# A change to a kernel

A Trainium2 kernel in raw Bass. Each change is traced through the code before it is run; then its result is given, and at the end why.

## The inputs

From the reference program:

~~~python
D_MODEL = 1024
BATCH = 1
SEQ = 1024
DEPTH = 1
DEC_BATCH = 8
DEC_SEQ = 4
PAST_LEN = 2048
PAGE_SIZE = 128
HEAD_DIM = 64
A_HEADS = 8
A_WIDTH = A_HEADS * HEAD_DIM
B_HEADS = 8
B_KV_HEADS = 2
B_GROUP = B_HEADS // B_KV_HEADS
B_WIDTH = B_HEADS * HEAD_DIM
B_KV_WIDTH = B_KV_HEADS * HEAD_DIM
MIX_WIDTH = A_WIDTH + B_WIDTH
DECAY_LORA = 64
ICLR_LORA = 64
GATE_LORA = 128
SHIFT_W = 3 * A_WIDTH + DECAY_LORA + ICLR_LORA + GATE_LORA
IN_W = SHIFT_W + B_WIDTH + 2 * B_KV_WIDTH
WINDOW = 128
ATTN_BLOCK = 128
N_GROUPS = 4
EXPERTS_PER_GROUP = 4
N_EXPERTS = N_GROUPS * EXPERTS_PER_GROUP
TOP_K_INNER = 2
EXPERT_FF = 512
MOE_BLOCK = 128
RMS_EPS = 1e-6
LNX_EPS = 64e-5
DECAY_OFFSET = 0.5
kernel_name = "hymba_rwkv7_swa_sink_hiermoe_step"
~~~

The reference program's inputs, by name, type and shape:

~~~text
x_prompt: float32 [1, 1024, 1024]
x_sample: float32 [8, 4, 1024]
state_rwkv: float32 [1, 8, 8, 64, 64]
state_shift: float32 [1, 8, 1792]
cache_win_k: float32 [1, 8, 128, 2, 64]
cache_win_v: float32 [1, 8, 128, 2, 64]
norm_mix_g: float32 [1, 1024]
w_in: float32 [1, 1024, 2560]
mu_shift: float32 [1, 1792]
w_decay0: float32 [1, 512]
w_decay_up: float32 [1, 64, 512]
w_iclr0: float32 [1, 512]
w_iclr_up: float32 [1, 64, 512]
w_gate_up: float32 [1, 128, 512]
k_k: float32 [1, 512]
k_a: float32 [1, 512]
r_k: float32 [1, 8, 64]
lnx_g: float32 [1, 512]
lnx_b: float32 [1, 512]
attn_sink: float32 [1, 8]
attn_norm_g: float32 [1, 512]
w_out: float32 [1, 1024, 1024]
norm_ffn_g: float32 [1, 1024]
w_route_group: float32 [1, 1024, 4]
b_route_group: float32 [1, 4]
w_route_expert: float32 [1, 1024, 16]
b_route_expert: float32 [1, 16]
w_exp_gate: float32 [1, 16, 1024, 512]
w_exp_up: float32 [1, 16, 1024, 512]
w_exp_down: float32 [1, 16, 512, 1024]
norm_final_g: float32 [1024]
~~~

## The kernel

This version passes the check below. Parts that the changes do not touch are left out, as marked.

~~~python
import numpy as np
import concourse.bass as bass
from concourse import mybir
from contextlib import ExitStack
F32 = mybir.dt.float32
I32 = mybir.dt.int32
U8 = mybir.dt.uint8
ALU = mybir.AluOpType
ACT = mybir.ActivationFunctionType
AX = mybir.AxisListType
P = 128
D = 1024
KB = D // P
SEQ = 1024
DB, DT = 8, 4
NS = DB * DT
TOK = SEQ + NS
HD = 64
# ... lines 19 to 26 left out
NE = NG * EPG
FF = 512
HP = AH // 2
NT = SEQ // P
# ... lines 31 to 34 left out
NTT = NT + 1
CAP = 160
ROUNDS = -(-TOK // CAP)
LV = 6
CH = 64
NC = SEQ // CH
NB_ = 2
JB = NT // NB_
DECAY = float(np.exp(-0.5))
# ... lines 44 to 50 left out
SEMS = """consts vecs_in lora_in shift_in pad_zero x0 x1 x2 x3 sumsq ms_ok std_ok h_ok hT_ps hT_ok vec_ps vec_ok w0 w1 w2 p_ps p_ok
# ... lines 52 to 56 left out
sa_pe sa_act sa_dve r_dve r_act r_pe
sv_out sv_in st_in pool sr_ok sy_out sy_in st_out ys_ps ys_ok
ln_ok fs_pe fs_dve fs_act f_mean f_yc f_sq f_var f_std f_gate f_sc f_mx wo_in x2_in g_in g_ps g_x2 g_lg
h2o0 h2o1 hot hot_ps i_ok n_rounds
xa_ps xa_ok xb_ps xb_ok gu_ps sl_ok ac_ok ya_ps yo_act yo_dve yst0 yst1 round_done passed s_ok dve_r xg0 xg1
fin """
def constants():
    i = np.arange(P)
    ident = np.eye(P)
    head_ones = (i[:, None] // HD == i[None, :] // HD) * 1.0
    strict = (i[:, None] < i[None, :]) * 1.0
    r, k = i % CH, np.arange(CH)
    m64 = np.concatenate([r[:, None] < k[None, :], r[:, None] <= k[None, :]], axis=1) * 1.0
    eye64 = np.tile(np.eye(HD), (2, 1))
    ones = np.ones((P, P))
    iota = np.tile(np.arange(CAP), (P, 1))
    tile_ = np.arange(NT + 1)
    tokid = i[:, None] + P * tile_[None, :]
    table = np.concatenate([ident, head_ones, head_ones / HD, strict, m64, eye64, ones, iota, tokid, tokid < TOK, -(TOK + i[:, None]), -4 * (TOK + P + i[:, None] % 32), i[:, None] // 32], axis=1)
    levels = []
    for lv in range(LV):
        m = 1 << lv
        low = (k[:, None] // (2 * m) == k[None, :] // (2 * m)) & (k[:, None] % (2 * m) >= m) & (k[None, :] % (2 * m) < m)
        levels += [np.tile(low, (2, 1)), np.tile(low.T, (2, 1))]
    level = np.concatenate(levels, axis=1).astype(np.float32)
    slopes = 2.0 ** (-8.0 * np.arange(1, BH + 1) / BH)
    j = np.arange(2 * P)
    dist = i[:, None] + P - j[None, :]
    ok = (dist >= 0) & (dist < WIN)
    bias = np.stack([np.where(ok, -s * dist, -1e30) for s in slopes], axis=1)
    g, b, t = i // NS, i % NS // DT, i % DT
    j = np.arange(WIN)
    dist = t[:, None] + WIN - j[None, :]
    old = np.where(dist < WIN, dist, -1)
    jb, jt = np.arange(NS) // DT, np.arange(NS) % DT
# ... lines 92 to 98 stand in the diff
VECS = ["norm_mix_g", "mu_shift", "w_decay0", "w_iclr0", "k_k", "k_a", "r_k", "lnx_g", "lnx_b", "attn_norm_g"]
VEC_ROWS = [8, 14, 4, 4, 4, 4, 4, 4, 4, 4]
def program(nc, i, o):
    ctx = ExitStack()
    with ctx:
# ... lines 104 to 107 left out
        table = sb("table", [P, sum(TABLE_W.values())])
        at, T = 0, {}
        for n in TABLE:
            T[n] = table[:, at:at + TABLE_W[n]]
            at += TABLE_W[n]
        ident = T["ident"]
        level = sb("level", [P, 2 * LV * CH], U8)
        vecs = sb("vecs", [P, sum(VEC_ROWS)])
        at, V = 0, {}
# ... lines 117 to 128 left out
        def part(at, n):
            assert at + n <= ARENA, (at, n)
            return arena[:, at:at + n]
# ... lines 132 to 137 left out
        T0 = WR0 + 3 * D
        KN0 = T0 + 5 * W1
        SH0 = KN0 + 9 * W1
        wr = part(WR0, 3 * D).rearrange("p (s b c) -> p s b c", s=3, b=KB)
        xt = part(T0, 4 * D).rearrange("p (s d) -> p s d", s=4)
        sqj = part(T0 + 4 * D, D)
# ... lines 144 to 157 left out
        NU = BKV * NT
# ... lines 159 to 162 left out
        vtok = part(A0, 1024).rearrange("p (c d) -> p c d", c=NT)
# ... lines 164 to 208 left out
        NTT = NT + 1
        MX = pT[:, 0:8, 1:1 + TOK]
        X20 = 8 * W
        X2 = part(X20, NTT * D).rearrange("p (t d) -> p t d", t=NTT)
        wo8 = part(WR0 + 6144, 8 * D).rearrange("p (b n) -> p b n", b=8)
# ... lines 214 to 219 left out
        h2 = part(VM0, 2 * D).rearrange("p (s d) -> p s d", s=2)
        sqj2 = part(WR0 + D, D)
        sqj3 = part(F0 + 8192 + D, D)
        h2T = part(VM0 + 2 * D, 2 * D).rearrange("p (s b t) -> p s b t", s=2, b=KB)
        gffn = part(WR0, D)
        wr20 = part(F0 + 8192 + 2 * D, KB * 20).rearrange("p (b n) -> p b n", b=KB)
        rbias = part(F0 + 8192 + 2 * D + 160, 20)
        R0 = F0 + 8192 + 2 * D + 180
        rt_ = {}
        for n, k in (("lg", 180), ("ga", 36), ("gb", 36), ("ohg", 36), ("prod", 144), ("leg", 36), ("oh1", 36), ("oh2", 36), ("OH1", 144), ("OH2", 144),
                     ("OHs", 144), ("tot", 144), ("rank", 144), ("cnt", 16), ("rk", 18), ("m", 9), ("gw", 9), ("m1", 9), ("m2", 9),
# ... lines 231 to 237 stand in the diff
        assert R0 + 2 * D <= ARENA, R0
        idxA = sb("idxA", [P, NE], I32)
# ... lines 240 to 246 left out
        h2_dram = nc.dram_tensor("h2_dram", [TOK, D], F32).ap()
        x_dram = nc.dram_tensor("x_dram", [TOK + CAP, D], F32).ap()
        E0 = X20 + NTT * D
        ew = part(E0, 2 * 3 * 4096)
        egate = [ew[:, n * 12288:n * 12288 + 4096].rearrange("p (b f) -> p b f", b=KB) for n in range(2)]
        eup = [ew[:, n * 12288 + 4096:n * 12288 + 8192].rearrange("p (b f) -> p b f", b=KB) for n in range(2)]
        edown = [ew[:, n * 12288 + 8192:(n + 1) * 12288].rearrange("p (b d) -> p b d", b=FF // P) for n in range(2)]
# ... lines 254 to 259 stand in the diff
        egl = part(4 * D + 2 * KB * CAP + 8 * CAP, 2 * CAP).rearrange("p (s c) -> p s c", s=2)
        Y0 = E0 + 24576
        eyA = part(Y0, 2 * D).rearrange("p (s d) -> p s d", s=2)
        assert Y0 + 2 * D <= F0 + 8192 + 2 * D + 180
        TQ = P // XB
        TD = D // TQ
        eyB = part(R0, 2 * TD).rearrange("p (s d) -> p s d", s=2)
        R0 += 2 * TD
        OHX = part(R0, 2 * NTT * 3 * NE).rearrange("p (m a e) -> p m a e", m=2 * NTT, a=3)
        R0 += 2 * NTT * 3 * NE
        wA = part(R0, NE)
        wB = part(R0 + NE, NE)
        assert R0 + 2 * NE <= ARENA
        yo = part(E0, NTT * D).rearrange("p (t d) -> p t d", t=NTT)
        x_quarters = x_dram.rearrange("r (j c) -> (r j) c", j=TQ)
        ps = ctx.enter_context(nc.psum_tensor("ps", [P, 8, 512], F32))
# ... lines 276 to 285 left out
        XL = [(0, 1), (1, 3), (3, 6), (6, NT)]
        X_IN = [16 * len(range(k, NTT, 4)) for k in range(4)]
        def toks(i):
            return P if i < NT else NS
        def cols(ap, i):
            if i < NT:
# ... lines 292 to 311 left out
        def alone(eng):
            eng.nop().then_inc(s["passed"], 1)
        @block.sync
        def _(sp):
            sp.dma_start(table[:, :], i["c_table"]).then_inc(s["consts"], 16)
            def load_x(t):
                if t >= 4:
                    sp.wait_ge(s["hT_ps"], 2 * (t - 3))
                src = i["x_prompt"][0, t * P:(t + 1) * P, :] if t < NT else i["x_sample"].rearrange("b t d -> (b t) d")
# ... lines 321 to 355 left out
            sp.dma_start(shin[:, :], i["state_shift"][0]).then_inc(s["shift_in"], 16)
# ... lines 357 to 360 left out
            sp.dma_start(levelf, i["c_level"]).then_inc(s["level_in"], 16)
            for dst, src in ((kc, "cache_win_k"), (vc, "cache_win_v")):
                sp.dma_start(dst, i[src][0].rearrange("b k v d -> k b (v d)")).then_inc(s["cache_in"], 16)
            sp.dma_start(abias, i["c_bias"]).then_inc(s["bias_in"], 16)
            sp.dma_start(sbias, i["c_sbias"]).then_inc(s["bias_in"], 16)
            sink = i["attn_sink"][0]
            sp.dma_start(sinkb, i["attn_sink"].to_broadcast([P, BH])).then_inc(s["bias_in"], 16)
            for kv in range(BKV):
                sp.dma_start(sinks[:, kv:kv + 1], sink[kv * GRP:(kv + 1) * GRP][:, None, None].to_broadcast([GRP, NS, 1])).then_inc(s["bias_in"], 16)
# ... lines 370 to 373 left out
            sp.dma_start(o["cache_win_v_prompt"][0, 0].rearrange("t v d -> t (v d)"), vtok[:, NT - 1, :]).then_inc(s["win_out"], 16)
            for n, (dst, src) in enumerate((("cache_win_k_sample", "cache_win_k"), ("cache_win_v_sample", "cache_win_v"))):
# ... lines 376 to 433 left out
            sp.dma_start(gffn, i["norm_ffn_g"].to_broadcast([P, D])).then_inc(s["g_in"], 16)
            sp.dma_start(wr20[:, :, 0:NG], i["w_route_group"][0].rearrange("(b p) n -> p b n", p=P)).then_inc(s["g_in"], 16)
            sp.dma_start(wr20[:, :, NG:NG + NE], i["w_route_expert"][0].rearrange("(b p) n -> p b n", p=P)).then_inc(s["g_in"], 16)
            sp.dma_start(rbias[:, 0:NG], i["b_route_group"].to_broadcast([P, NG])).then_inc(s["g_in"], 16)
            sp.dma_start(rbias[:, NG:NG + NE], i["b_route_expert"].to_broadcast([P, NE])).then_inc(s["g_in"], 16)
# ... lines 439 to 443 left out
            sp.dma_start(X2[:, 3, :], x_tiles[:, 3]).then_inc(s["x2_in"], 16)
            sp.wait_ge(s["f_mx"], 2 + 2 * HP)
# ... lines 446 to 451 stand in the diff
                sp.dma_start(o["state_rwkv_prompt"][0, 0, 2 * hp:2 * hp + 2].rearrange("h v k -> v h k"), Sout[hp].rearrange("v (h k) -> v h k", h=2)).then_inc(s["ptail_out"], 16)
            sp.wait_ge(s["ptail_out"], 16 * 6)
# ... lines 454 to 467 left out
            def one_round(r, later):
                if later:
# ... lines 470 to 478 left out
            with sp.Fori(1, ROUNDS) as r:
                with sp.If(rounds > r):
                    sp.wait_ge(s["round_done"], r)
                    alone(sp)
                    one_round(r, True)
            sp.wait_ge(s["round_done"], rounds)
            alone(sp)
            x_rows = x_dram[0:SEQ].rearrange("(t p) d -> p t d", p=P)
            for n, (a, b) in enumerate(XL):
                sp.dma_start(X2[:, a:b, :], x_rows[:, a:b]).then_inc(s[f"x{n}"], 16)
            sp.dma_start(X2[0:NS, NT, :], x_dram[SEQ:TOK]).then_inc(s["x3"], 16)
            for t in range(NTT):
                sp.wait_ge(s["fin"], t + 1)
                dst = o["y_prompt"][0, t * P:(t + 1) * P, :] if t < NT else o["y_sample"].rearrange("b t d -> (b t) d")
# ... lines 493 to 506 left out
        def _(pe):
# ... lines 508 to 510 left out
            pe.transpose(ps[:, 7, 0:nv], vecs_rows[:, :], ident[0:nv, 0:nv]).then_inc(s["vec_ps"], 1)
            def x_turn(t):
                pe.wait_ge(s["h_ok"], t + 1)
                n = toks(t)
                for j in range(2):
                    if t >= 2:
                        pe.wait_ge(s["hT_ok"], 2 * (t - 2) + j + 1)
                    for k in range(4):
                        last = pe.transpose(ps[:, 2 + 2 * (t % 2) + j, k * n:(k + 1) * n], xt[0:n, t % 4, (4 * j + k) * P:(4 * j + k + 1) * P],
                                            ident[0:n, 0:n])
# ... lines 521 to 538 left out
            def shift_turn():
                pe.wait_ge(s["shift_in"], 16)
                for c in range(14):
                    last = pe.transpose(ps[:, 7, P + c * DB:P + (c + 1) * DB], shin[:, c * P:(c + 1) * P], ident[0:DB, 0:DB])
                last.then_inc(s["shT_ps"], 1)
            def lora(hp):
                c = slice(hp * P, (hp + 1) * P)
                if hp == 0:
# ... lines 547 to 550 left out
                    pe.wait_ge(s["ob_ok"], NT)
# ... lines 552 to 861 left out
            def sf_turn(h, bank):
# ... lines 863 to 865 left out
                pe.transpose(ps[0:HD, bank, 0:P], NBT[h][:, chunk(NC - 1)], ident).then_inc(s["sf_ps"], 1)
            def g_mean(h, p, bank):
# ... lines 868 to 872 left out
                pe.matmul(ps[:, bank, :], T["head_mean"], YT[h][:, piece(p)], start=True, stop=True).then_inc(s["f_mean"], 1)
            def g_var(h, p, bank):
# ... lines 875 to 877 left out
                pe.matmul(ps[:, bank, :], T["head_mean"], gsq[:, piece(p)], start=True, stop=True).then_inc(s["f_var"], 1)
# ... lines 879 to 890 left out
            def y_mean():
                pe.wait_ge(s["ys_ok"], 1)
                pe.matmul(ps[:, 6, 0:P], T["head_mean"], yS.rearrange("p h t -> p (h t)"), start=True, stop=True).then_inc(s["fs_pe"], 1)
# ... lines 894 to 980 left out
            def later(b):
# ... lines 982 to 987 left out
            later(4)
            g_var(3, 0, 7)
            g_var(3, 1, 2)
            later(5)
            g_gate(3, 0, 3)
            later(6)
# ... lines 994 to 1001 left out
            for t in range(NTT):
# ... lines 1003 to 1006 left out
                for j in range(2):
                    if t >= 1:
                        pe.wait_ge(s["hT_ok"], 2 * NTT + 2 * (t - 1) + j + 1)
                    for k in range(4):
                        last = pe.transpose(ps[:, 2 + 4 * j, k * n:(k + 1) * n], h2[0:n, t % 2, (4 * j + k) * P:(4 * j + k + 1) * P], ident[0:n, 0:n])
# ... lines 1012 to 1014 left out
                    pe.wait_ge(s["g_in"], 16 * 5)
                for k in range(KB):
# ... lines 1017 to 1024 stand in the diff
                    if not first:
                        pe.wait_ge(s["xa_ok"], 2 * g + (j - 1))
                    for k in range(4):
                        last = pe.transpose(ps[:, j, k * P:(k + 1) * P], xgA[:, a, (4 * j + k) * P:(4 * j + k + 1) * P], ident)
                    last.then_inc(s["xa_ps"], 1)
                if not first:
                    pe.wait_ge(s["xb_ok"], g)
                    alone(pe)
                for k in range(KB):
                    last = pe.transpose(ps[:, 2, k * XB:(k + 1) * XB], xgB[:, a, k * P:(k + 1) * P], ident[0:XB, 0:XB])
                last.then_inc(s["xb_ps"], 1)
            def gate_up(g, a, first):
# ... lines 1037 to 1039 left out
                for f in range(4):
                    if not (first and f < 2):
                        pe.wait_ge(s["ac_ok"], 4 * g + (f - 1))
                    for n, w in enumerate((egate, eup)):
                        for k in range(KB):
                            last = pe.matmul(ps[:, 3 + f % 2, n * CAP:(n + 1) * CAP], w[a][:, k, f * P:(f + 1) * P], xgT[:, a, k, :],
                                             start=(k == 0), stop=(k == KB - 1))
                    last.then_inc(s["gu_ps"], 1)
            def down(g, a, first):
# ... lines 1049 to 1058 left out
                for k in range(4):
                    for j in range(TQ):
                        last = pe.matmul(ps[j * XB:(j + 1) * XB, 7, 0:TD], eact[:, a, k, P:CAP], edown[a][:, k, j * TD:(j + 1) * TD],
# ... lines 1062 to 1076 stand in the diff
                turn(g0 + 1, 1, False)
                down(g0, 0, True)
                gate_up(g0 + 1, 1, False)
# ... lines 1080 to 1091 left out
            with pe.Fori(1, ROUNDS) as r:
                with pe.If(rounds > r):
                    pe.wait_ge(s["round_done"], r)
                    alone(pe)
                    one_round(r, True)
        @block.scalar
        def _(act):
# ... lines 1099 to 1104 left out
            def evict(q):
# ... lines 1106 to 1112 left out
                act.copy(pT[:, pos, a:a + m], ps[:, q % 2, 0:m]).then_inc(s["p_ok"], 1)
                if n >= 6 and g == 2:
                    act.wait_ge(s["p_ok"], q + 1)
                    c = SRC_BLOCK[pos]
                    act.copy(pT[:, pos, 1 + SEQ:W:DT + 1], shT[:, c * DB:(c + 1) * DB]).then_inc(s["prev_ok"], 1)
# ... lines 1118 to 1120 left out
            def gates(hp):
# ... lines 1122 to 1126 left out
                for g, (dst, bias) in enumerate(((tA, "w_decay0"), (tB, "w_iclr0"))):
                    for n, (a, m) in enumerate(G3B):
                        last = act.activation(dst[:, a:a + m], ps[:, 2 + 3 * g + n, 0:m], ACT.Sigmoid, bias=V[bias][:, hp:hp + 1])
# ... lines 1130 to 1147 left out
            def smp_copy(hp):
                for n in range(2):
# ... lines 1150 to 1152 left out
                    act.copy(smp[:, 3 * n:3 * n + 3, :], ps[0:NP5, 2 + n, 0:3 * P].rearrange("p (a c) -> p a c", a=3)).then_inc(s["smp_ok"], 1)
                act.wait_ge(s["ptail_ps"], hp + 1)
                for n, f in enumerate((K_, R_, V_)):
                    c = SRC_BLOCK[f(hp)]
                    last = act.copy(shout[:, c * P:(c + 1) * P], ps[0:1 + DB, 4, n * P:(n + 1) * P])
                last.then_inc(s["ptail_ok"], 1)
            def v_turned():
                act.wait_ge(s["sa_pe"], 1)
                act.copy(vtok.rearrange("p c d -> p (c d)").rearrange("p (b c) -> p b c", b=2), ps[:, 2:4, :])
                act.copy(klast, ps[:, 4, 0:P])
                act.copy(kvnew, ps[0:NS, 4, P:3 * P]).then_inc(s["sa_act"], 1)
            def a_exp(u):
# ... lines 1165 to 1167 left out
                for g in range(GRP):
                    last = act.activation(sc[:, u % 2, g, a:], sc[:, u % 2, g, a:], ACT.Exp, bias=ast[:, 4 * (u % 2) + g:4 * (u % 2) + g + 1],
                                          accum_out=ast[:, 8 + 4 * (u % 2) + g:9 + 4 * (u % 2) + g])
                last.then_inc(s["e_ok"], 1)
            def a_turned(u):
# ... lines 1173 to 1177 left out
                act.copy(pt[:, kv, :, first:, :], ps[:, 4:6, :].rearrange("p b (h k q) -> p (b h) k q", h=2, k=2)[:, :, first:, :]).then_inc(s["pt_ok"], 1)
            def a_store(t):
                act.wait_ge(s["ob_ps"], t + 1)
                act.copy(pT[:, Q_:Q_ + GRP, 1 + t * P:1 + (t + 1) * P], ps[:, 6, :].rearrange("p (g q) -> p g q", g=GRP)).then_inc(s["ob_ok"], 1)
            def s_cached(n):
                act.wait_ge(s["sa_pe"], 2 + n)
                act.copy(kcT[:, 4 * n:4 * n + 4, :].rearrange("p b k -> p (b k)"), ps[:, 7, :]).then_inc(s["sa_act"], 1)
            def s_scored(kv):
                act.wait_ge(s["sa_pe"], 4 + kv)
                act.copy(sst0[:, kv * P:(kv + 1) * P], ps[:, 7, 0:P])
                act.copy(sst1[:, kv * P:(kv + 1) * P], ps[0:NS, 7, P:2 * P]).then_inc(s["sa_act"], 1)
# ... lines 1189 to 1193 left out
            def s_turned():
                act.wait_ge(s["sa_pe"], 7)
                act.copy(spk0, ps[:, 7, 0:2 * P])
                act.copy(spk1, ps[0:NS, 7, 2 * P:4 * P]).then_inc(s["sa_act"], 1)
            def s_store():
                act.wait_ge(s["sa_pe"], 8)
                act.copy(qs[:, :], ps[:, 7, 0:P]).then_inc(s["sa_act"], 1)
# ... lines 1201 to 1221 left out
            act.copy(vecs[:, :], ps[:, 7, 0:sum(VEC_ROWS)]).then_inc(s["vec_ok"], 1)
            for t in range(1, 5):
                norm(t)
            for h in range(120):
# ... lines 1226 to 1230 left out
                elif h == 15:
                    act.wait_ge(s["shT_ps"], 1)
                    act.copy(shT[:, :], ps[:, 7, P:P + 14 * DB]).then_inc(s["shT_ok"], 1)
# ... lines 1234 to 1256 left out
            def b_root(p):
                act.wait_ge(s["f_var"], 2 * p + 2)
                act.activation(ps[:, 3, :], ps[:, 3, :], ACT.Ln, scale=1.0 / (BH * HD), bias=eps[:, 0:1]).then_inc(s["ln_ok"], 1)
                act.wait_ge(s["ln_ok"], HP + p + 1)
                act.activation(ps[:, 3, :], ps[:, 3, :], ACT.Exp, scale=-0.5).then_inc(s["f_std"], 1)
            def sf_copy(h, bank):
                act.wait_ge(s["sf_ps"], h + 1)
                act.copy(Sout[h], ps[0:HD, bank, 0:P]).then_inc(s["sf_ok"], 1)
# ... lines 1265 to 1268 left out
            def g_log(h, p, bank):
                act.wait_ge(s["f_var"], 4 + 2 * h + p + 1)
                act.activation(ps[:, bank, :], ps[:, bank, :], ACT.Ln, bias=eps[:, 1:2]).then_inc(s["ln_ok"], 1)
# ... lines 1272 to 1274 left out
            def y_copy():
                act.wait_ge(s["ys_ps"], 1)
                act.copy(yS.rearrange("p h t -> p (h t)"), ps[:, 6, 0:P]).then_inc(s["ys_ok"], 1)
# ... lines 1278 to 1281 left out
            def y_log():
                act.wait_ge(s["fs_pe"], 2)
                act.activation(grsS[:, 0:P], ps[:, 6, 0:P], ACT.Ln, bias=eps[:, 1:2])
                act.activation(grsS[:, P:P + NS], ps[:, 6, P:P + NS], ACT.Ln, scale=1.0 / (BH * HD), bias=eps[:, 0:1]).then_inc(s["fs_act"], 1)
# ... lines 1286 to 1288 left out
            for hp in range(HP):
# ... lines 1290 to 1292 left out
                for b in range(NB_):
# ... lines 1294 to 1297 left out
                    act.copy(Vt[:, b].rearrange("p j c -> p (j c)"), ps[:, 4 * b, :]).then_inc(s["rt_act"], 1)
                    act.wait_ge(s["rt_ps"], 4 * m + 3)
                    act.copy(Kt[:, b].rearrange("p j c -> p (j c)"), ps[:, 4 * b + 2, :]).then_inc(s["rt_act"], 1)
                    if m == 0:
                        act.wait_ge(s["scaled"], 2 * HP)
                    act.copy(TL[:, b], T["eye64"][:, None, :].to_broadcast([P, 2 * JB, CH])).then_inc(s["r_eye"], 1)
                    act.copy(TT[:, b], T["eye64"][:, None, :].to_broadcast([P, 2 * JB, CH])).then_inc(s["r_eye"], 1)
                for b in range(NB_):
                    m = 2 * hp + b
                    act.wait_ge(s["rg_ps"], m + 1)
                    act.copy(ZG[:, b, :, :, HD:], ps[:, 4 * b + 2:4 * b + 4, 0:JB * CH].rearrange("p u (j c) -> p u j c", j=JB)).then_inc(s["rg_ok"], 1)
# ... lines 1309 to 1311 left out
                for lv in range(1, LV):
                    for b in range(NB_):
                        act.wait_ge(s["ru_ps"], nth(hp, b, lv, LV - 1))
                        act.copy(U[:, b].rearrange("p (u j) t -> p u (j t)", u=2), ps[:, 4 * b:4 * b + 2, 0:JB * CH]).then_inc(s["ru_ok"], 1)
# ... lines 1316 to 1322 left out
                    elif hp == 1:
# ... lines 1324 to 1327 left out
                        elif lv == 5:
                            act.wait_ge(s["ptail_ps"], HP + 1)
                            act.copy(shout2, ps[0:1 + DB, 3, 0:2 * P]).then_inc(s["ptail_ok"], 1)
# ... lines 1331 to 1335 left out
                for b in range(NB_):
                    m = 2 * hp + b
                    act.wait_ge(s["rm_ps"], m + 1)
                    for u in range(2):
                        act.copy(M[:, b, u].rearrange("p j c -> p (j c)"), ps[:, 4 * b + u, :]).then_inc(s["rm_ok"], 1)
                for b in range(NB_):
                    m = 2 * hp + b
                    act.wait_ge(s["ryl_ps"], m + 1)
                    act.copy(by_chunk(YT[hp], b), ps[:, 4 * b + 2:4 * b + 4, 0:JB * CH].rearrange("p e (j t) -> p e j t", j=JB)).then_inc(s["ryl_ok"], 1)
# ... lines 1345 to 1362 left out
            for t in range(NTT):
# ... lines 1364 to 1369 left out
                act.activation(stat[0:n, 10 + t:11 + t], stat[0:n, t:t + 1], ACT.Sqrt, scale=1.0 / D, bias=eps[0:n, 0:1]).then_inc(s["std_ok"], 1)
                for j in range(2):
                    act.wait_ge(s["hT_ps"], 2 * NTT + 2 * t + j + 1)
                    if t >= 2:
                        act.wait_ge(s["g_lg"], t - 1)
                    act.copy(h2T[:, t % 2, 4 * j:4 * j + 4, 0:n], ps[:, 2 + 4 * j, 0:4 * n].rearrange("p (k c) -> p k c", k=4)).then_inc(s["hT_ok"], 1)
            act.wait_ge(s["r_dve"], 1)
# ... lines 1377 to 1382 stand in the diff
                    act.copy(xgT[:, a, 4 * j:4 * j + 4, 0:P], ps[:, j, :].rearrange("p (k c) -> p k c", k=4)).then_inc(s["xa_ok"], 1)
            def silu(g, a, first):
                for f in range(4):
# ... lines 1386 to 1388 left out
                    act.activation(egl[:, f % 2, :], ps[:, 3 + f % 2, 0:CAP], ACT.Silu).then_inc(s["sl_ok"], 1)
            def rows_out(r, e):
                g = NE * r + e
                if e >= 2:
                    act.wait_ge(s[f"yst{e % 2}"], 16 * NE * r + 32 * (e // 2))
# ... lines 1394 to 1399 stand in the diff
                    if e:
                        rows_out(r, e - 1)
                    silu(g0 + e, e % 2, e == 0)
# ... lines 1403 to 1406 left out
            with act.Fori(1, ROUNDS) as r:
                with act.If(rounds > r):
                    act.wait_ge(s["round_done"], r)
                    alone(act)
                    one_round(r, True)
            act.activation(stat[:, 40:41], eps[:, 0:1], ACT.Sqrt)
            for t in range(NTT):
                n = toks(t)
                for k, (a, b) in enumerate(XL):
# ... lines 1416 to 1419 left out
                act.activation(stat[0:n, 10 + t:11 + t], stat[0:n, t:t + 1], ACT.Sqrt, scale=1.0 / D, bias=eps[0:n, 0:1]).then_inc(s["std_ok"], 1)
        @block.vector
        def _(dve):
            chain = [0]
            def link(ins):
                chain[0] += 1
                ins.then_inc(s["dve"], 1)
                dve.wait_ge(s["dve"], chain[0])
# ... lines 1428 to 1433 left out
            def x_scale(t):
                n = toks(t)
                dve.wait_ge(s["sumsq"], t + 1)
                dve.tensor_scalar(stat[0:n, 10 + t:11 + t], stat[0:n, t:t + 1], 1.0 / D, RMS_EPS, ALU.mult, ALU.add).then_inc(s["ms_ok"], 1)
# ... lines 1438 to 1440 left out
            def x_turned(t):
# ... lines 1442 to 1444 left out
                for j in range(2):
# ... lines 1446 to 1449 left out
                    if t < NT:
                        dve.tensor_tensor(dst, src, g[:, :, None].to_broadcast([P, 4, n]), ALU.mult).then_inc(s["hT_ok"], 1)
# ... lines 1452 to 1463 left out
            def prepare(hp):
# ... lines 1465 to 1473 left out
                for c in range(NT):
                    last = dve.tensor_tensor_scan(tE[:, c * P:(c + 1) * P], T["ones"], tA[:, c * P:(c + 1) * P], 0.0, ALU.mult, ALU.add)
# ... lines 1476 to 1478 left out
                link(dve.tensor_tensor(c3, c3, gam[:, 0, hp, :][:, :, None].to_broadcast([P, NC, CH]), ALU.subtract))
# ... lines 1480 to 1482 left out
                for g, (a, m) in enumerate(G3B):
# ... lines 1484 to 1530 left out
            def a_norm(u):
# ... lines 1532 to 1537 left out
                dve.tensor_tensor(pn[:, :, a:], sc[:, b, :, a:], ast[:, 56 + 4 * b:60 + 4 * b][:, :, None].to_broadcast([P, GRP, 2 * P - a]), ALU.mult).then_inc(s["p_norm"], 1)
# ... lines 1539 to 1545 left out
            def s_norm():
# ... lines 1547 to 1549 left out
                dve.tensor_tensor(ssc, ssc, ast[:, 44:46][:, :, None].to_broadcast([P, 2, 160]), ALU.mult).then_inc(s["sa_dve"], 1)
# ... lines 1551 to 1623 left out
            def r_outer(hp, b):
# ... lines 1625 to 1629 left out
                dve.tensor_tensor(by_chunk(z_of(hp), b), src[:, 1], T["eye64"][:, None, None, :].to_broadcast([P, 2, JB, HD]), ALU.add).then_inc(s["re_ok"], 1)
            def r_states(hp, b):
# ... lines 1632 to 1634 left out
                dve.tensor_tensor(by_chunk(NBT[hp], b), ps[:, 4 * b:4 * b + 2, 0:JB * CH].rearrange("p e (j t) -> p e j t", j=JB),
                                  g[:, :, :, None].to_broadcast([P, 2, JB, HD]), ALU.mult).then_inc(s["rs_ok"], 1)
# ... lines 1637 to 1754 left out
            X = rt_
            by = lambda n, k: X[n].rearrange("p (t k) -> p t k", k=k)
            wide = lambda ap, k: ap[:, :, None].to_broadcast([P, NTT, k])
            lg = by("lg", 20)
            first4 = T["iota"][:, 0:4][:, None, :].to_broadcast([P, NTT, 4])
            def first_max(src, top, out, tmp):
                link(dve.tensor_tensor(tmp, src, wide(top, 4), ALU.is_equal))
                link(dve.scalar_tensor_tensor(out, first4, -4.0, tmp, ALU.add, ALU.mult))
                link(dve.tensor_reduce(X["den"], out, AX.X, ALU.min))
                link(dve.tensor_tensor(out, out, wide(X["den"], 4), ALU.is_equal))
            link(dve.memset(lg[:, NT, :], 0.0))
            dve.wait_ge(s["g_lg"], NTT)
            link(dve.tensor_tensor(lg[:, 0:NT, :], ps[:, 3, 0:NT * 20].rearrange("p (t k) -> p t k", k=20), rbias[:, None, :].to_broadcast([P, NT, 20]), ALU.add))
            link(dve.tensor_tensor(lg[0:NS, NT, :], ps[0:NS, 3, NT * 20:NTT * 20], rbias[0:NS, :], ALU.add))
            link(dve.tensor_reduce(X["m"], lg[:, :, 0:NG], AX.X, ALU.max))
            dve.tensor_tensor(by("ga", 4), lg[:, :, 0:NG], wide(X["m"], 4), ALU.subtract).then_inc(s["r_dve"], 1)
            first_max(lg[:, :, 0:NG], X["m"], by("ohg", 4), by("oh2", 4))
            le = lg[:, :, NG:].rearrange("p t (g j) -> p t g j", g=NG)
            pr = X["prod"].rearrange("p (t g j) -> p t g j", t=NTT, g=NG)
            leg, oh1, oh2 = by("leg", 4), by("oh1", 4), by("oh2", 4)
            link(dve.tensor_tensor(pr, le, by("ohg", 4)[:, :, :, None].to_broadcast([P, NTT, NG, EPG]), ALU.mult))
# ... lines 1776 to 1781 stand in the diff
            first_max(leg, X["m2"], oh2, by("ga", 4))
            dve.tensor_tensor(X["m2"], X["m2"], X["m1"], ALU.subtract).then_inc(s["r_dve"], 1)
            link(dve.tensor_reduce(X["gw"], by("gb", 4), AX.X, ALU.add))
            for name, oh in (("OH1", oh1), ("OH2", oh2)):
# ... lines 1786 to 1792 stand in the diff
            link(dve.tensor_tensor(X["den"], X["den"], X["gw"], ALU.mult))
            link(dve.reciprocal(wts2[:, 0, :], X["den"]))
            link(dve.tensor_tensor(wts2[:, 1, :], wts2[:, 0, :], X["m2"], ALU.mult))
            for k, name in enumerate(("OH1", "OH2")):
                ks = slice(k * NTT, (k + 1) * NTT)
# ... lines 1798 to 1811 stand in the diff
                link(dve.tensor_reduce(X["rk"][:, ks], by("prod", NE), AX.X, ALU.add))
            def turned(g, a):
                dve.wait_ge(s["xb_ps"], g + 1)
                dve.tensor_copy(xgT[:, a, :, P:CAP], ps[:, 2, 0:KB * XB].rearrange("p (k c) -> p k c", k=KB)).then_inc(s["xb_ok"], 1)
            def product(g, a):
                for f in range(4):
                    dve.wait_ge(s["sl_ok"], 4 * g + (f + 1))
                    dve.tensor_tensor(eact[:, a, f, :], egl[:, f % 2, :], ps[:, 3 + f % 2, CAP:2 * CAP], ALU.mult).then_inc(s["ac_ok"], 1)
# ... lines 1820 to 1827 left out
            def one_round(r, later):
                steps = [0]
                def again(ins):
# ... lines 1831 to 1842 stand in the diff
                again(dve.tensor_scalar(X["t16"], ps[:, 7, NE:2 * NE], -1.0, T["spareA"], ALU.add, ALU.mult))
                again(dve.tensor_tensor(X["t16"], ps[:, 7, 0:NE], X["t16"], ALU.add))
                dve.tensor_copy(rowA[:, :], X["t16"])
                again(dve.tensor_scalar(X["u16"], ps[:, 6, NE:2 * NE], -1.0, T["spareB"], ALU.add, ALU.mult))
                again(dve.scalar_tensor_tensor(X["u16"], ps[:, 6, 0:NE], float(TQ), X["u16"], ALU.mult, ALU.add))
                again(dve.tensor_scalar(X["u16"], X["u16"], T["quarter"], None, ALU.add))
# ... lines 1849 to 1861 stand in the diff
                    turned(g0 + e, e % 2)
                    if e:
                        rows_out(r, e - 1)
# ... lines 1865 to 1870 left out
            with dve.Fori(1, ROUNDS) as r:
                with dve.If(rounds > r):
                    dve.wait_ge(s["round_done"], r)
                    alone(dve)
                    one_round(r, True)
            def final(t):
# ... lines 1877 to 1883 stand in the diff
                final(t)
        @block.gpsimd
        def _(pool):
# ... lines 1887 to 1889 left out
            pool.tensor_copy(level[:, :], levelf).then_inc(s["level_ok"], 1)
# ... lines 1891 to 1897 left out
            def link(ins):
                chain[0] += 1
                ins.then_inc(s["pool"], 1)
                pool.wait_ge(s["pool"], chain[0])
# ... lines 1902 to 1911 left out
            for t in range(DT):
                row = lambda a: svv[:, t, a, :][:, None, :].to_broadcast([P, HD // 2, HD])
# ... lines 1914 to 1916 left out
                link(pool.tensor_tensor(stm, row(1), ssa[:, :, None].to_broadcast([P, HD // 2, HD]), ALU.mult))
                link(pool.tensor_tensor(sst, sst, stm, ALU.add))
                for vh in range(2):
                    q = slice(vh * HD, (vh + 1) * HD)
                    v = svv[q, t, 5, vh * (HD // 2):(vh + 1) * (HD // 2)]
                    last = pool.tensor_tensor(stm[q], svv[q, t, 2, :][:, None, :].to_broadcast([HD, HD // 2, HD]), v[:, :, None].to_broadcast([HD, HD // 2, HD]), ALU.mult)
# ... lines 1923 to 1927 left out
            def scatter(r, e):
# ... lines 1929 to 1933 left out
                alone(pool)
                for dst, src, rows in ((x_dram, eyA, rowA), (x_quarters, eyB, rowB)):
                    pool.indirect_dma_start(dst, bass.IndirectOffsetOnAxis(rows[:, e:e + 1], 0), src[:, e % 2, :], None,
                                            compute_op=ALU.add).then_inc(s[f"yst{e % 2}"], 16)
            def gather(dst, src, idx):
                return pool.indirect_dma_start(dst, None, src, bass.IndirectOffsetOnAxis(idx, 0))
# ... lines 1940 to 1951 stand in the diff
                    if e >= 3:
                        scatter(r, e - 3)
# ... lines 1954 to 1961 left out
            with pool.Fori(1, ROUNDS) as r:
                with pool.If(rounds > r):
                    pool.wait_ge(s["round_done"], r)
                    alone(pool)
                    one_round(r, True)
def kernel(**inputs):
# ... lines 1968 to 1971 left out
    for name, a in {**inputs, **constants()}.items():
        a = np.ascontiguousarray(a)
        arrays[f"in_{name}"] = a
        ins[name] = nc.dram_tensor(f"in_{name}", a.shape, mybir.dt.from_np(a.dtype), kind="ExternalInput").ap()
    shapes = {
        "y_prompt": (1, SEQ, D), "y_sample": (DB, DT, D),
# ... lines 1978 to 1987 left out
~~~

## The check

Each version is built for the chip and then run in the instruction-level simulator with its race detector on. The run must end, and the outputs must be finite and agree with the reference within bounds. A version can fail by a data race, a semaphore race, a deadlock, NaN or inf, wrong values, a read of memory that it has not written, or a refusal by the build. The simulator fills memory that was never written with NaN and refuses most reads of bytes that still belong to an earlier tile. The race detector takes semaphore waits and drains, with what follows from them, as order. Queue order serves between TensorE's matmuls and transposes, except in the row-tile case below; on another engine it does not order a compute instruction's write after an earlier compute instruction's read, whatever the distance. It also counts as data races, when nothing orders them, two engines on one PSUM bank and 32-partition quadrant, reads included; two matmuls from different row tiles of one tiling mode into one bank and quadrant; and two Pool instructions in which different Q7 cores both read or both write the same 16 partitions, the cores being counted from each operand's start partition. A wait on an engine's compute instruction covers its earlier compute instructions. Most reads of SBUF or PSUM bytes last written under another tensor's name are refused, padding included.

## Change 1, to the kernel above

~~~diff
--- before.py
+++ after.py
@@ -92,7 +92,9 @@
     new = np.where((b[:, None] == jb) & (jt[None, :] <= t[:, None]), t[:, None] - jt[None, :], -1)
     dist = np.concatenate([old, new], axis=1)
     sbias = np.stack([np.where(dist >= 0, -slopes[kv * GRP + g][:, None] * dist, -1e30) for kv in range(BKV)], axis=1)
-    return {"c_table": table.astype(np.float32), "c_level": level, "c_bias": bias.astype(np.float32),
+    e, u = np.arange(P), np.arange((NT + 1) * NE)
+    prefix = ((e[:, None] % NE == u[None, :] % NE) & (e[:, None] // NE < u[None, :] // NE)) * 1.0
+    return {"c_prefix": prefix.astype(np.float32), "c_table": table.astype(np.float32), "c_level": level, "c_bias": bias.astype(np.float32),
             "c_sbias": sbias.astype(np.float32)}
 TABLE = ["ident", "head_ones", "head_mean", "strict", "m64", "eye64", "ones", "iota", "tokid", "valid", "spareA", "spareB", "quarter"]
 TABLE_W = dict(ident=P, head_ones=P, head_mean=P, strict=P, m64=P, eye64=HD, ones=P, iota=CAP, tokid=NT + 1, valid=NT + 1, spareA=1, spareB=1, quarter=1)
@@ -231,7 +233,8 @@
                      ("den", 9), ("mc", 1), ("nr", 1), ("cmp", 1), ("t16", 16), ("u16", 16)):
             rt_[n] = part(R0, k)
             R0 += k
-        hot = part(R0, 2 * CAP).rearrange("p (s r) -> p s r", s=2)
+        slots = part(R0, CAP)
+        tcol = part(R0 + CAP, 1)
         R0 += 2 * CAP
         gfin = part(R0, D)
         R0 += D
@@ -254,6 +257,9 @@
         XB = CAP - P
         xgA = part(0, 2 * D).rearrange("p (s d) -> p s d", s=2)
         xgB = part(2 * D, 2 * D).rearrange("p (s d) -> p s d", s=2)[0:XB]
+        hot = part(4 * D, 2 * NTT * CAP).rearrange("p (m r) -> p m r", m=2 * NTT)
+        HOTS = [(0, 2), (2, 6), (6, 10), (10, 14), (14, 18)]
+        NHOT = len(HOTS) + 2
         xgT = part(4 * D, 2 * KB * CAP).rearrange("p (s b c) -> p s b c", s=2, b=KB)
         eact = part(4 * D + 2 * KB * CAP, 2 * 4 * CAP).rearrange("p (s f c) -> p s f c", s=2, f=4)
         assert 4 * D + 2 * KB * CAP + 10 * CAP <= X20
@@ -446,6 +452,7 @@
             sp.wait_ge(s["x2_in"], 32)
             sp.dma_start(X2[:, 4:NT, :], x_tiles[:, 4:NT]).then_inc(s["x2_in"], 16)
             sp.dma_start(X2[0:NS, NT, :], i["x_sample"].rearrange("b t d -> (b t) d")).then_inc(s["x2_in"], 16)
+            sp.dma_start(rt_["tot"], i["c_prefix"]).then_inc(s["shift_in"], 16)
             sp.dma_start(gfin, i["norm_final_g"][None, :].to_broadcast([P, D])).then_inc(s["shift_in"], 16)
             sp.wait_ge(s["sf_ok"], HP)
             for hp in range(HP):
@@ -1017,8 +1024,12 @@
                     last = pe.matmul(ps[0:n, 3, t * 20:(t + 1) * 20], h2T[:, t % 2, k, 0:n], wr20[:, k, :], start=(k == 0), stop=(k == KB - 1))
                 last.then_inc(s["g_lg"], 1)
             pe.wait_ge(s["r_dve"], 3)
-            pe.matmul(ps[:, 7, 0:NTT * NE], T["strict"], rt_["OHs"], start=True, stop=True)
-            pe.matmul(ps[:, 7, NTT * NE:2 * NTT * NE], T["ones"], rt_["OHs"], start=True, stop=True).then_inc(s["r_pe"], 1)
+            pe.matmul(ps[:, 6, 0:1], rt_["OHs"][:, 0:P], T["ones"][:, 0:1], start=True, stop=True).then_inc(s["r_pe"], 1)
+            pe.matmul(ps[:, 7, 0:NTT * NE], T["strict"], rt_["OHs"], start=True, stop=False)
+            pe.wait_ge(s["r_act"], 3)
+            pe.wait_ge(s["shift_in"], 48)
+            pe.matmul(ps[:, 7, 0:NTT * NE], tcol.to_broadcast([P, P]), rt_["tot"], start=False, stop=True).then_inc(s["r_pe"], 1)
+            pe.matmul(ps[:, 4, 0:NTT * NE], T["ones"], rt_["OHs"], start=True, stop=True).then_inc(s["r_pe"], 1)
             def turn(g, a, first):
                 pe.wait_ge(s[f"xg{a}"], 16 * g + (32 - 16 * a))
                 for j in range(2):
@@ -1062,15 +1073,26 @@
                                          start=(k == 0), stop=(k == 3), tile_position=(0, j * XB))
                 last.then_inc(s["ya_ps"], 1)
             def one_round(r, later):
-                for m in range(2 * NTT):
-                    pe.wait_ge(s["hot"], 2 * NTT * r + m + 1)
-                    rhs = OHX[:, m].rearrange("p a e -> p (a e)")
-                    pe.matmul(ps[:, 7, 0:3 * NE], hot[:, m % 2, 0:P], rhs, start=(m == 0), stop=(m == 2 * NTT - 1))
+                for k, (a, b) in enumerate(HOTS):
+                    pe.wait_ge(s["hot"], NHOT * r + k + 1)
+                    for m in range(a, b):
+                        c = HD * (m % 2)
+                        last = pe.matmul(ps[c:c + 3 * NE, 5, 0:CAP], OHX[:, m].rearrange("p a e -> p (a e)"), hot[:, m, :],
+                                         start=(m < 2), stop=(m >= 2 * NTT - 2), tile_position=(0, c))
+                last.then_inc(s["hot_ps"], 1)
+                pe.wait_ge(s["hot"], NHOT * r + NHOT)
+                if not later:
+                    pe.wait_ge(s["r_act"], 4)
+                for c in (0, HD):
+                    rows, eye = slots[c:c + 3 * NE], ident[c:c + 3 * NE, c:c + 3 * NE]
+                    last = pe.matmul(ps[:, 7, 0:3 * NE], rows[:, 0:P], eye, start=(c == 0), stop=(c > 0), tile_position=(c, 0))
+                last.then_inc(s["hot_ps"], 1)
+                for c in (0, HD):
+                    rows, eye = slots[c:c + 3 * NE], ident[c:c + 3 * NE, c:c + 3 * NE]
                     for j in range(TQ):
-                        last = pe.matmul(ps[j * XB:(j + 1) * XB, 6, 0:3 * NE], hot[:, m % 2, P:CAP], rhs,
-                                         start=(m == 0), stop=(m == 2 * NTT - 1), tile_position=(0, j * XB))
-                    last.then_inc(s["hot_ps"], 1)
-                pe.wait_ge(s["i_ok"], r + 1)
+                        last = pe.matmul(ps[j * XB:(j + 1) * XB, 6, 0:3 * NE], rows[:, P:CAP], eye, start=(c == 0), stop=(c > 0), tile_position=(c, j * XB))
+                last.then_inc(s["hot_ps"], 1)
+                pe.wait_ge(s["i_ok"], 2 * r + 2)
                 g0 = NE * r
                 turn(g0, 0, True)
                 gate_up(g0, 0, True)
@@ -1377,6 +1399,10 @@
             act.activation(rt_["gb"], rt_["ga"], ACT.Exp).then_inc(s["r_act"], 1)
             act.wait_ge(s["r_dve"], 2)
             act.activation(rt_["m2"], rt_["m2"], ACT.Exp).then_inc(s["r_act"], 1)
+            act.wait_ge(s["r_pe"], 1)
+            act.copy(tcol, ps[:, 6, 0:1]).then_inc(s["r_act"], 1)
+            act.wait_ge(s["r_pe"], 3)
+            act.copy(rt_["rank"], ps[:, 4, 0:NTT * NE]).then_inc(s["r_act"], 1)
             def turned(g, a):
                 for j in range(2):
                     act.wait_ge(s["xa_ps"], 2 * g + (j + 1))
@@ -1394,6 +1420,8 @@
                 act.wait_ge(s["ya_ps"], 3 * g + 1)
                 act.activation(eyA[:, e % 2, 0:512], ps[:, 5, :], ACT.Copy, scale=wA[:, e:e + 1]).then_inc(s["yo_act"], 1)
             def one_round(r, later):
+                act.wait_ge(s["hot_ps"], 3 * r + 1)
+                act.copy(slots[HD:HD + 3 * NE, :], ps[HD:HD + 3 * NE, 5, 0:CAP]).then_inc(s["hot"], 1)
                 g0 = NE * r
                 for e in range(NE):
                     turned(g0 + e, e % 2)
@@ -1776,6 +1804,7 @@
             link(dve.tensor_reduce(leg, pr.rearrange("p t g j -> p t j g"), AX.X, ALU.add))
             link(dve.tensor_reduce(X["m1"], leg, AX.X, ALU.max))
             first_max(leg, X["m1"], oh1, oh2)
+            link(dve.tensor_tensor(by("ohg", 4), by("ohg", 4), wide(T["valid"], 4), ALU.mult))
             link(dve.scalar_tensor_tensor(leg, oh1, -1e30, leg, ALU.mult, ALU.add))
             link(dve.tensor_reduce(X["m2"], leg, AX.X, ALU.max))
             dve.wait_ge(s["r_act"], 1)
@@ -1786,7 +1815,6 @@
                 O = X[name].rearrange("p (t g j) -> p t g j", t=NTT, g=NG)
                 link(dve.tensor_tensor(O, by("ohg", 4)[:, :, :, None].to_broadcast([P, NTT, NG, EPG]),
                                        oh[:, :, None, :].to_broadcast([P, NTT, NG, EPG]), ALU.mult))
-                link(dve.tensor_tensor(by(name, NE), by(name, NE), wide(T["valid"], NE), ALU.mult))
             dve.tensor_tensor(X["OHs"], X["OH1"], X["OH2"], ALU.add).then_inc(s["r_dve"], 1)
             dve.wait_ge(s["r_act"], 2)
             link(dve.tensor_scalar(X["den"], X["m2"], 1.0, None, ALU.add))
@@ -1798,14 +1826,8 @@
                 dve.tensor_tensor(OHX[:, ks, 0], by(name, NE), wide(T["tokid"], NE), ALU.mult)
                 dve.tensor_copy(OHX[:, ks, 1], by(name, NE))
                 link(dve.tensor_tensor(OHX[:, ks, 2], by(name, NE), wide(wts2[:, k, :], NE), ALU.mult))
-            dve.wait_ge(s["r_pe"], 1)
-            link(dve.tensor_copy(X["rank"], ps[:, 7, 0:NTT * NE]))
-            link(dve.tensor_copy(X["tot"], ps[:, 7, NTT * NE:2 * NTT * NE]))
-            rank, tot = by("rank", NE), by("tot", NE)
-            link(dve.memset(X["cnt"], 0.0))
-            for t in range(NTT):
-                link(dve.tensor_tensor(rank[:, t, :], rank[:, t, :], X["cnt"], ALU.add))
-                link(dve.tensor_tensor(X["cnt"], X["cnt"], tot[:, t, :], ALU.add))
+            dve.wait_ge(s["r_pe"], 2)
+            rank = ps[:, 7, 0:NTT * NE].rearrange("p (t e) -> p t e", e=NE)
             for k, name in enumerate(("OH1", "OH2")):
                 ks = slice(k * NTT, (k + 1) * NTT)
                 link(dve.tensor_tensor(by("prod", NE), by(name, NE), rank, ALU.mult))
@@ -1831,12 +1853,15 @@
                     steps[0] += 1
                     ins.then_inc(s["dve_r"], 1)
                     dve.wait_ge(s["dve_r"], STEPS * r + steps[0])
-                for m in range(2 * NTT):
-                    if m >= 2:
-                        dve.wait_ge(s["hot_ps"], 2 * NTT * r + m - 1)
-                    dve.tensor_scalar(hot[:, m % 2, :], T["iota"], X["rk"][:, m:m + 1], None, ALU.is_equal).then_inc(s["hot"], 1)
-                dve.wait_ge(s["hot_ps"], 2 * NTT * r + 2 * NTT)
-                dve.tensor_copy(idxA[:, :], ps[:, 7, 0:NE])
+                for a, b in HOTS:
+                    n = b - a
+                    dve.tensor_tensor(hot[:, a:b, :], T["iota"][:, None, :].to_broadcast([P, n, CAP]), X["rk"][:, a:b][:, :, None].to_broadcast([P, n, CAP]),
+                                      ALU.is_equal).then_inc(s["hot"], 1)
+                dve.wait_ge(s["hot_ps"], 3 * r + 1)
+                dve.tensor_copy(slots[0:3 * NE, :], ps[0:3 * NE, 5, 0:CAP]).then_inc(s["hot"], 1)
+                dve.wait_ge(s["hot_ps"], 3 * r + 2)
+                dve.tensor_copy(idxA[:, :], ps[:, 7, 0:NE]).then_inc(s["i_ok"], 1)
+                dve.wait_ge(s["hot_ps"], 3 * r + 3)
                 dve.tensor_copy(idxB[0:XB, :], ps[0:XB, 6, 0:NE]).then_inc(s["i_ok"], 1)
                 dve.tensor_copy(wA, ps[:, 7, 2 * NE:3 * NE])
                 dve.tensor_copy(wB, ps[:, 6, 2 * NE:3 * NE])
@@ -1849,13 +1874,15 @@
                 again(dve.tensor_copy(rowB[:, :], X["u16"]))
                 dve.nop().then_inc(s["s_ok"], 1)
                 if not later:
+                    dve.wait_ge(s["r_act"], 4)
+                    link(dve.tensor_reduce(X["cnt"], X["rank"].rearrange("p (t e) -> p e t", e=NE), AX.X, ALU.add))
                     link(dve.tensor_reduce(X["mc"], X["cnt"], AX.X, ALU.max))
                     link(dve.memset(X["nr"], 1.0))
                     for j in range(1, ROUNDS):
                         link(dve.tensor_scalar(X["cmp"], X["mc"], float(CAP * j), None, ALU.is_gt))
                         link(dve.tensor_tensor(X["nr"], X["nr"], X["cmp"], ALU.add))
                     dve.tensor_copy(nround[:, :], X["nr"]).then_inc(s["n_rounds"], 1)
-                dve.wait_ge(s["hot"], 2 * NTT * r + 2 * NTT)
+                dve.wait_ge(s["hot"], NHOT * r + NHOT)
                 again(dve.tensor_scalar(X["rk"], X["rk"], float(-CAP), None, ALU.add))
                 g0 = NE * r
                 for e in range(NE):
@@ -1877,7 +1904,7 @@
                 n = toks(t)
                 dve.wait_ge(s["std_ok"], 2 * NTT + t + 1)
                 if t == 0:
-                    dve.wait_ge(s["shift_in"], 32)
+                    dve.wait_ge(s["shift_in"], 48)
                 link(dve.reciprocal(stat[0:n, 20 + t:21 + t], stat[0:n, 10 + t:11 + t]))
                 dve.scalar_tensor_tensor(yo[0:n, t, :], X2[0:n, t, :], stat[0:n, 20 + t:21 + t], gfin[0:n, :], ALU.mult, ALU.mult).then_inc(s["fin"], 1)
             for t in range(NTT):
@@ -1940,12 +1967,15 @@
             pool.wait_ge(s["h2o0"], 32 * 5)
             pool.wait_ge(s["h2o1"], 32 * 4)
             def one_round(r, later):
-                pool.wait_ge(s["i_ok"], r + 1)
+                pool.wait_ge(s["i_ok"], 2 * r + 1)
                 for e in range(NE):
                     if e >= 2:
                         pool.wait_ge(s["xb_ps"], NE * r + (e - 1))
                     alone(pool)
                     gather(xgA[:, e % 2, :], h2_dram, idxA[:, e:e + 1]).then_inc(s[f"xg{e % 2}"], 16)
+                    if e == 0:
+                        pool.wait_ge(s["i_ok"], 2 * r + 2)
+                        alone(pool)
                     gather(xgB[:, e % 2, :], h2_dram, idxB[0:XB, e:e + 1]).then_inc(s[f"xg{e % 2}"], 16)
                     if e == 2:
                         pool.wait_ge(s["s_ok"], r + 1)
~~~

### Trace

1. Hunks in the diff's order.
 - `constants`: adds `c_prefix` [128,144].
 - `rt_` area: the old two-slot `hot` (320 columns) becomes `slots` (160) plus `tcol` (1), with the same `R0` growth.
 - `hot` moves to `part(4 * D, 18 * 160)`. `HOTS` has 5 groups, so `NHOT` = 7.
 - sync: a DMA into `rt_["tot"]` on `shift_in`, before `gfin`.
 - PE ranks: bank 6 column 0, bank 7 columns 0:144 (two accumulating matmuls), bank 4; `r_pe` rises to 3.
 - PE `one_round`: bank 5 on column tiles 0 and 64; then bank 7 and bank 6 from `slots`, with tile rows `c` = 0 and 64. `hot_ps` counts 3 per round.
 - ACT: `tcol` and `rank` copies (`r_act` 3, 4); upper half of `slots`.
 - DVE: `valid` multiplied into `ohg`; rank read from PSUM; batched `hot`; lower half of `slots`; `i_ok` twice per round; `cnt` by reduction; waits rewritten.
 - pool: `i_ok` counts 2r+1 and 2r+2.

2. `prefix`: does it reproduce the removed loop? The loop added to tile t the totals of tiles before t. `OHs[:, 0:P]` holds tiles 0..7 times 16 experts. `pe.matmul(ps[:, 6, 0:1], rt_["OHs"][:, 0:P], T["ones"][:, 0:1])` puts total (t,e) on partition 16t+e. The broadcast `tcol` against `prefix` then gives every row the sum over k with equal expert and smaller tile. For u=0 that is 0; for u=16 it is `tcol[0]`; for u=143 it is tiles 0..7 of expert 15. Tile 8 is never a predecessor. The arithmetic is the same.

3. `rt_["tot"]` has one printed writer, the DMA. `shift_in` was 16 from `shin`; the two later DMAs bring it to 48. PE waits for 48 and so does DVE's `final`. Two DMAs share the semaphore, but both waits ask for the complete sum, so a partial count cannot pass them. The earlier occupants of those arena bytes are in omitted lines. `assert R0 + 2 * D <= ARENA` sees no growth, since `R0 += 2 * CAP` stays.

4. Can the `r_pe`/`r_act` exchange lock? PE incs `r_pe` 1, issues the `strict` matmul, and waits for `r_act` 3. ACT reaches `r_act` 3 after `r_dve` 1, `r_dve` 2 and `r_pe` 1. All precede it, since PE itself needed `r_dve` 3. PE then incs 2 and 3. ACT needs 3 for the `rank` copy, and DVE needs 2. No cycle.

5. Banks at that point. ACT reads bank 6 while PE writes bank 7. ACT reads bank 4 while DVE reads bank 7 and PE may write bank 5. These are different banks. The accumulation in bank 7 has `start=True` then `start=False`, with nothing in bank 7 between. PE's later write to bank 4 is behind `pe.wait_ge(s["r_act"], 4)`. DVE's last read of rank in bank 7 comes before its `hot` increments, which PE awaits before rewriting bank 7. Closed.

6. `valid`: it is now multiplied into `ohg`, [P,9,4]. `leg` was formed earlier, so `m1`, `m2` and the weights do not change. `O = ohg * oh` is zero for padding rows, as before.

7. `hot` spans columns 4096 to 6976. It overlaps `xgT` (4096..6656) and part of `eact` (6656..7936). Are the later writes ordered? ACT writes `xgT` after `xa_ps`, and DVE after `xb_ps`. Both are increments by PE after its reads of `hot`, and a wait covers earlier matmuls. `eact` follows `sl_ok`, later still. In round 1, DVE rewrites `hot` after `round_done`. The old `pT` bytes were last used by PE before `g_lg` reached 9, which DVE awaited. Closed as far as the printed lines go.

8. The `hot` semaphore, round 0: DVE incs 1..5 and PE waits for 1, 2, 3, 4, 5. Then DVE and ACT each add one after `hot_ps` 1, which PE raises only after seeing 5. PE and DVE wait for 7, which needs both. Round 1 waits for 8..12, then 14. Two engines increment it, yet no wait can be met by one in place of the other. `hot_ps` runs 1,2,3, then 4,5,6. `i_ok` is 1,2 then 3,4, matching pool's waits.

9. Bank 5 matmuls: K=128 and M=48, tile positions (0,0) for even m and (0,64) for odd m. Outputs are partitions 0:48 (quadrants 0, 1) and 64:112 (quadrants 2, 3). `start` holds for m=0 and m=1, one per half; `stop` for m=16 and m=17. Same tile row, disjoint quadrants. DVE reads 0:48 and ACT reads 64:112 of bank 5 together, again in different quadrants. Sound.

10. The `slots` matmuls: `last = pe.matmul(ps[:, 7, 0:3 * NE], rows[:, 0:P], eye, start=(c == 0), stop=(c > 0), tile_position=(c, 0))`.
 - c=0: stationary on partitions 0..47, K=48, so it fits a 64-row tile at row 0; output is all 128 partitions of bank 7, columns 0:48.
 - c=64: partitions 64..111, K=48, a 64-row tile at row 64; the same output bytes, accumulating.
 Operands start at the partitions their tile positions name, so they are legal. But is the second ordered after the first? Nothing stands between them: the loop body has only the matmul, and the single increment follows the loop. PE queue order is the only candidate.

11. The Trainium skill's page on PSUM says that different row tiles may not write one bank and quadrant at the same time: two such writes in one tiling mode raise the collision error or give silently wrong sums, and software must synchronise them. The check likewise takes queue order between TensorE instructions except across row tiles of one tiling mode in one bank and quadrant. Both instructions have 64 rows by 128 columns of tile, so the mode is the same, and all four quadrants of bank 7 are shared. Accumulation does not excuse it, since `start=False` on c=64 needs the first result already there.

12. Bank 6 repeats it. For c=0, j=0..3 write `ps[j*32:(j+1)*32, 6, 0:48]` from row tile 0; for c=64 the same four slices come from row tile 64. Four column tiles intervene, but none supplies a wait. Each quadrant gets a conflicting pair.

13. Could anything order them by accident? `pe.wait_ge(s["hot"], ...)` and `r_act` 4 both come before the c loop. `hot_ps` is raised by c=64 only. No drain or PE self-wait appears. The replaced code had all these matmuls at row 0 with K=128, so the exposure is new.

14. Remaining places. `cnt` reduces ACT's `rank` copy after `r_act` 4; all partitions hold the same totals. `idxA` is read from bank 7 after `hot_ps` 2 while PE writes bank 6, another bank. The first `xgB` gather follows `i_ok` 2 through an added wait.

15. Weighing: values, counts and buffer lifetimes hold in the printed code. The unordered pair of row tiles into bank 7, met in round 0 on every schedule, is the first fault, with bank 6 behind it. The forecast is a data race of the PSUM conflict kind. The remaining doubt is whether a 48-row operand at row 0 is treated as the same tiling mode as the one at row 64.

Verdict before the run: it fails with a data race (chance of passing: 9 in 100).

### Result

The version failed with a data race.

~~~text
PsumBankConflict: PSUM bank conflict (core 0): PE WRITE(ps) and the earlier PE WRITE(ps) both use PSUM bank 7, partitions 0-31, and nothing orders them: the earlier instruction is PE instruction #4859 and engine PE is only synchronized with PE instructions through #4858. PSUM collision: two Tensor Engine matmuls from different row tiles (stationary operands at SBUF partitions 0 and 64, tiling mode 64x128) write the same PSUM bank quadrant (partitions 0-127 and 0-127) without ordering. The PE array runs different row tiles of one tiling mode concurrently; on trn2 this is NRT error 1004 (PSUM_COLLISION) at 4 or more fp32 columns per matmul and silently wrong sums at 1-2 columns.
Prior Instruction I-5910 :  PE Matmult wait:S[r_act]>=4 out=[dt.float32@ps_set+3584:[[4096, 128], [1, 48]]] in=[dt.float32@table_set:[[1013, 48], [1, 48]], dt.float32@arena_set+45870:[[49580, 48], [1, 128]]] start_tensor_calc=True stop_tensor_calc=False tile_size=(64, 128) tile_position=(0, 0) 
Current Instruction I-5911 :  PE Matmult out=[dt.float32@ps_set+3584:[[4096, 128], [1, 48]]] in=[dt.float32@table_set+64896:[[1013, 48], [1, 48]], dt.float32@arena_set+3218990:[[49580, 48], [1, 128]]] start_tensor_calc=False stop_tensor_calc=True tile_size=(64, 128) tile_position=(64, 0)  update:S[hot_ps]++1
~~~

## Trying a fix

Steps 10 and 11 found this fault, and step 12 its bank 6 twin: I-5911 at row 64 follows I-5910 at row 0 into bank 7 in mode 64x128, with no PE self-wait. A repair can make PE await its row-0 matmuls before any row-64 one; one wait serves both banks, with `hot_ps` recounted to four per round.

~~~diff
--- before.py
+++ after.py
@@ -1085,12 +1085,13 @@
                     pe.wait_ge(s["r_act"], 4)
                 for c in (0, HD):
+                    if c > 0:
+                        pe.wait_ge(s["hot_ps"], 4 * r + 2)
                     rows, eye = slots[c:c + 3 * NE], ident[c:c + 3 * NE, c:c + 3 * NE]
                     last = pe.matmul(ps[:, 7, 0:3 * NE], rows[:, 0:P], eye, start=(c == 0), stop=(c > 0), tile_position=(c, 0))
-                last.then_inc(s["hot_ps"], 1)
-                for c in (0, HD):
-                    rows, eye = slots[c:c + 3 * NE], ident[c:c + 3 * NE, c:c + 3 * NE]
+                    if c > 0:
+                        last.then_inc(s["hot_ps"], 1)
                     for j in range(TQ):
                         last = pe.matmul(ps[j * XB:(j + 1) * XB, 6, 0:3 * NE], rows[:, P:CAP], eye, start=(c == 0), stop=(c > 0), tile_position=(c, j * XB))
-                last.then_inc(s["hot_ps"], 1)
+                    last.then_inc(s["hot_ps"], 1)
                 pe.wait_ge(s["i_ok"], 2 * r + 2)
                 g0 = NE * r
@@ -1421,5 +1422,5 @@
                 act.activation(eyA[:, e % 2, 0:512], ps[:, 5, :], ACT.Copy, scale=wA[:, e:e + 1]).then_inc(s["yo_act"], 1)
             def one_round(r, later):
-                act.wait_ge(s["hot_ps"], 3 * r + 1)
+                act.wait_ge(s["hot_ps"], 4 * r + 1)
                 act.copy(slots[HD:HD + 3 * NE, :], ps[HD:HD + 3 * NE, 5, 0:CAP]).then_inc(s["hot"], 1)
                 g0 = NE * r
@@ -1858,9 +1859,9 @@
                     dve.tensor_tensor(hot[:, a:b, :], T["iota"][:, None, :].to_broadcast([P, n, CAP]), X["rk"][:, a:b][:, :, None].to_broadcast([P, n, CAP]),
                                       ALU.is_equal).then_inc(s["hot"], 1)
-                dve.wait_ge(s["hot_ps"], 3 * r + 1)
+                dve.wait_ge(s["hot_ps"], 4 * r + 1)
                 dve.tensor_copy(slots[0:3 * NE, :], ps[0:3 * NE, 5, 0:CAP]).then_inc(s["hot"], 1)
-                dve.wait_ge(s["hot_ps"], 3 * r + 2)
+                dve.wait_ge(s["hot_ps"], 4 * r + 3)
                 dve.tensor_copy(idxA[:, :], ps[:, 7, 0:NE]).then_inc(s["i_ok"], 1)
-                dve.wait_ge(s["hot_ps"], 3 * r + 3)
+                dve.wait_ge(s["hot_ps"], 4 * r + 4)
                 dve.tensor_copy(idxB[0:XB, :], ps[0:XB, 6, 0:NE]).then_inc(s["i_ok"], 1)
                 dve.tensor_copy(wA, ps[:, 7, 2 * NE:3 * NE])
~~~

The wait for `4 * r + 2` follows the last row-0 matmul, whose increment covers all five of them, so both banks are closed. Per round `hot_ps` now counts bank 5, row tile 0, bank 7 complete, bank 6 complete; the ACT and DVE waits match 1, 3 and 4. Only PE raises it, and the increments that this wait counts all come before it in PE's queue, so PE cannot lock there. The risk left is an unprinted `hot_ps` wait, or a hidden fault such as the earlier use of the bytes of `tot`; both look less likely than a pass. Chance of passing: 83 in 100.

The patched version passed the check.

The run confirms that the completion wait orders both bank pairs and that the recount holds; the patched version was not run on a chip. The patch cures the fault. It gives up the overlap of the two row tiles, and `idxA` now also waits for the four row-0 matmuls of bank 6, which touch nothing it reads. Bank 6 got the same mend here, though no run tested either bank alone.

## Why change 1 failed

The deciding rule is printed in the check and in the message: queue order between TensorE matmuls does not serve across row tiles of one tiling mode that write one PSUM bank and quadrant. The message reports the pair although the second matmul accumulates (`start_tensor_calc=False`). The Trainium skill's PSUM page says the same of the chip. Before the change these lines were protected because every matmul had K = 128 in row tile 0.

On a chip the PSUM page measures error 1004 at 4 or more fp32 columns, so it would be harmed too; this kernel on a chip is not run.

The trace in hindsight. Steps 10 and 11 decided it. The mode 64x128 in the message settles the doubt in step 15 about a 48-row operand.

Step 12 is false in one count: "Four column tiles intervene". For each `j`, three other column tiles stand between the `c` = 0 and `c` = 64 writes. Its conclusion for bank 6 follows from the same rule, but the failing run stopped at bank 7, so no run showed that conflict. Step 13 says that `hot_ps` "is raised by c=64 only"; the bank 5 matmuls raise it too, but before the `c` loops, so nothing is ordered by it there.

Steps 3 and 7 rested partly on left-out lines about earlier users of the arena bytes. The patched version keeps those placements, and no fault arose from them in the simulator.

To carry over. When a K = 128 matmul is split into partial-row matmuls that accumulate into one PSUM bank and quadrant, list each one's row tile and tiling mode and look for a completion wait or an explicit drain between different row tiles of one mode, since neither PE queue order nor `start=False` orders them.
